# Transformer block with compressed attention, gated convolution mixing and a convolutional feed-forward

A Trainium2 kernel in Tile, and a series of changes to it. Each change is traced through the code, then its result is given.

The kernel projects a normalised 512 x 1024 input, runs causal attention over compressed and full keys with a relative bias, mixes in a gated convolution, and ends with an output projection and a gated convolutional feed-forward. A `Stream` loads each large weight on the Sync queue into one of three `raw` slots, then ScalarE and VectorE or GpSimd split it into a high and a low part in a ring of four tiles (five tiles of `w_o` go to `ph2` instead), which TensorE multiplies into PSUM banks. The negated bias row of each head goes from `vec` through the DRAM tiles `vd` and `vrows` into `U`, where each partition holds the row shifted by its own index. The startup section stands under `tc.manual_schedule()`, and the attention loop draws the remaining projections from a generator between its own steps. Tile tracks the accesses to each tile and places the waits between engines, queues and reused slots.

## The inputs

The reference program's inputs, by name, type and shape:

~~~text
x: float32 [1, 512, 1024]
norm_mix_pre: float32 [1, 1024]
norm_mix_post: float32 [1, 1024]
norm_ffn_pre: float32 [1, 1024]
norm_ffn_post: float32 [1, 1024]
w_in: float32 [1, 1024, 2840]
pe_cmp_k: float32 [1, 32, 64]
pe_cmp_v: float32 [1, 32, 64]
w_cmp_k1: float32 [1, 2048, 256]
w_cmp_k2: float32 [1, 256, 64]
w_cmp_v1: float32 [1, 2048, 256]
w_cmp_v2: float32 [1, 256, 64]
rel_bias: float32 [8, 32]
conv_mix_w: float32 [1, 3, 512]
w_out: float32 [1, 1024, 1024]
w_ffn_up: float32 [1, 1024, 5632]
ffn_conv_w: float32 [1, 3, 5632]
w_ffn_down: float32 [1, 2816, 1024]
~~~

## The kernel

This version passes the check below.

~~~python
import math
from contextlib import ExitStack, nullcontext
import numpy as np
import concourse.bass as bass
import concourse.tile as tile
from concourse import mybir
from concourse._compat import with_exitstack
from concourse.masks import make_identity
F32 = mybir.dt.float32
F32R = mybir.dt.float32r
AF = mybir.ActivationFunctionType
ALU = mybir.AluOpType
AX = mybir.AxisListType
S = 512
D = 1024
P = 128
NT = S // P
KT = D // P
HD = 64
NH = 8
NG = 2
NB = 32
NCMP = 31
DFF = 2816
NF = DFF // P
EPS = 1e-6
BIG = 1e30
ORDER = ("c1 q2:4 h0 q2:4 h1 q3:4 h2 q3:4 h3 g0:4 h4 g0:4 h5 x0:4 h6 x0:4 h7 s b0 "
         "g1 x1 b1 g2 x2 b2 g3 x3 b3")
LOADS = "T0 g w T1 T2 w b T3 T4 T5 w T6 T7", "x0 x1 v x2 x3 s0", "s1"
T_TILES = 20
WARM = 8
def f32(ap):
    return ap.bitcast(F32)
class Stream:
    def __init__(self, tc, nc, raw, ring, items, loads=3, splits=2):
        self.tc, self.nc, self.raw, self.ring, self.items = tc, nc, raw, ring, items
        self.loads, self.splits = loads, splits
        self.raws, self.tiles = [], []
        self.at = 0
        self.early = False
        self.pool_lo = set()
        self.pieces = {}
        self.other = {}
    def _load(self):
        n = len(self.raws)
        src, cols, name = self.items[n][:3]
        t = self.raw.tile([P, 1024], F32, tag="raw", name=f"raw_{name}")
        self.nc.sync.dma_start(t[:, :cols], src)
        self.raws.append(t)
    def _split(self):
        n = len(self.tiles)
        _, cols, name = self.items[n][:3]
        pool, tag, bufs = self.other.get(name, (self.ring, "ring", None))
        t = pool.tile([P, 2, 1024], F32R, tag=tag, bufs=bufs, name=f"w_{name}")
        eng = self.nc.gpsimd if name in self.pool_lo else self.nc.vector
        step = self.pieces.get(name, cols)
        for c in range(0, cols, step):
            cs = slice(c, c + step)
            self.nc.scalar.activation(t[:, 0, cs], self.raws[n][:, cs], AF.Copy)
            eng.tensor_tensor(t[:, 1, cs], self.raws[n][:, cs], f32(t[:, 0, cs]), op=ALU.subtract)
        self.tiles.append(t)
    def ahead(self, splits, loads):
        last = len(self.items)
        while len(self.tiles) < min(self.at + splits, last):
            while len(self.raws) <= len(self.tiles):
                self._load()
            with self.tc.high_priority(30) if self.early else nullcontext():
                self._split()
        while len(self.raws) < min(self.at + loads, last):
            self._load()
    def next(self, ahead=None):
        ahead = self.splits if ahead is None else ahead
        self.ahead(1, 1)
        t = self.tiles[self.at]
        self.at += 1
        self.ahead(ahead, ahead + self.loads)
        return t
@with_exitstack
def block_kernel(ctx: ExitStack, tc: tile.TileContext, a, out):
    nc = tc.nc
    MM = nc.tensor.matmul
    act = nc.scalar.activation
    const = ctx.enter_context(tc.tile_pool(name="const", bufs=1))
    rawp = ctx.enter_context(tc.tile_pool(name="rawp", bufs=3))
    ringp = ctx.enter_context(tc.tile_pool(name="ringp", bufs=4))
    hpool = ctx.enter_context(tc.tile_pool(name="hpool", bufs=1))
    ps = ctx.enter_context(tc.tile_pool(name="ps", bufs=1, space=bass.MemoryType.PSUM))
    dram = ctx.enter_context(tc.tile_pool(name="dram", bufs=1, space=bass.MemoryType.DRAM))
    def bank(tag, bufs, name):
        return ps.tile([P, 512], F32, tag=tag, bufs=bufs, name=name)
    mm_bank = lambda name: bank("mm", 3, name)
    sc_bank = lambda name: bank("sc", 2, name)
    pt_bank = lambda name: bank("pt", 2, name)
    o_bank = lambda name: bank("o", 1, name)
    def split(hi, lo, src):
        act(hi, src, AF.Copy)
        nc.vector.tensor_tensor(lo, src, f32(hi), op=ALU.subtract)
    VK = [0, 2, 5, KT]
    items = [(a["w_v"][:, 280 * VK[n]:280 * VK[n + 1]], 280 * (VK[n + 1] - VK[n]), f"v{n}") for n in range(3)]
    wt = lambda n, name: (a["w_t"][n].rearrange("p k c -> p (k c)"), 1024, name)
    c1 = lambda c: (a["w_c1"][c].rearrange("p l c -> p (l c)"), 1024, f"c1_{c}")
    items += [wt(2, "k0"), wt(3, "k1"), wt(0, "c0"), wt(4, "q0"), wt(5, "q1"), wt(1, "c1")]
    named = {"q2": wt(6, "q2"), "q3": wt(7, "q3")}
    named.update({f"h{c}": c1(c) for c in range(8)})
    named.update({f"{n}{c}": wt(8 + 3 * c + k, f"t{n}{c}") for c in range(4) for k, n in enumerate("gxb")})
    steps = {"s": 1, "q2": 8, "q3": 8, "c1": 8}
    steps.update({f"h{c}": 2 for c in range(8)})
    steps.update({f"{n}{c}": 8 for c in range(4) for n in "gxb"})
    order = []
    for what in ORDER.split():
        name, _, count = what.partition(":")
        order.append((name, int(count) if count else steps[name]))
    assert {n for n, _ in order} == set(steps) and all(sum(c for n, c in order if n == k) == v for k, v in steps.items())
    done_by = lambda names: max(sum(c for _, c in order[:n + 1]) for n, (k, _) in enumerate(order) if k in names)
    PRE1, PRE2, TOTAL = done_by(["q2", "q3", "c1"]), done_by(["s"]), sum(steps.values())
    seen = {"c1"}
    for name, _ in order:
        if name not in seen and name in named:
            items.append(named[name])
            seen.add(name)
    OK = [4, 5, 6, 7, 0, 1, 2, 3]
    items += [(a["w_o"][k * P:(k + 1) * P, :], 1024, f"o{k}") for k in OK]
    UP = [m + h * NF for m in range(NF) for h in range(2)]
    items += [(a["w_u"][m].rearrange("p k c -> p (k c)"), 1024, f"u{m}") for m in UP]
    items += [(a["w_d"][f * P:(f + 1) * P, :], 1024, f"d{f}") for f in range(NF)]
    W = Stream(tc, nc, rawp, ringp, items)
    W.pieces["v0"] = 280
    W.pool_lo |= {f"c1_{c}" for c in range(8)}
    def mm3(dst, wh, wl, xh, xl, first, last):
        MM(dst, wh, xh, start=first, stop=False)
        MM(dst, wh, xl, start=False, stop=False)
        MM(dst, wl, xh, start=False, stop=last)
    opool_cm = tc.tile_pool(name="opool", bufs=2)
    opool = opool_cm.__enter__()
    ph1_cm = tc.tile_pool(name="ph1", bufs=1)
    ph1 = ph1_cm.__enter__()
    def r16(name, dt=F32):
        return ph1.tile([P, 4096], dt, tag="r16", bufs=3, name=name)
    def t2(name):
        return ph1.tile([P, 520], F32, tag="t2", bufs=3, name=name)
    startup = tc.manual_schedule()
    startup.__enter__()
    first = const.tile([P, 1], F32, name="first")
    nc.vector.memset(first, 0.0)
    act(first, first, AF.Exp)
    gT = const.tile([P, KT], F32, name="gT")
    xT = r16("xT").rearrange("p (k s) -> p k s", k=KT)
    xt = r16("xt").rearrange("p (t d) -> p t d", t=NT)
    oh = t2("oh")
    relT = const.tile([NB, NH], F32, name="relT")
    zero = ph1.tile([P, S], F32R, tag="pth", bufs=2, name="zero")
    nc.vector.memset(f32(zero), 0.0)
    wu = mm_bank("wu")
    for n in range(WARM):
        MM(wu, zero[:, :P], zero, start=n == 0, stop=n == WARM - 1)
    vec = t2("vec")
    vbig = ph1.tile([NH, P], F32, tag="gz", bufs=1, name="vbig")
    nc.gpsimd.memset(vbig, BIG)
    vd = dram.tile([NH, 640], F32, name="vd")
    vrows = [dram.tile([P, 4 * 640], F32, name=f"vrows{n}") for n in range(2)]
    def load(what):
        if what == "w":
            W.ahead(0, len(W.raws) + 1)
        elif what == "g":
            nc.sync.dma_start(gT, a["g_mix_pre"])
        elif what == "b":
            nc.sync.dma_start(oh[:NB, :S], a["onehot"])
            nc.sync.dma_start(relT, a["relT"])
        elif what == "v":
            nc.sync.dma_start(vd[:, :S], vec[:NH, :S])
            nc.sync.dma_start(vd[:, S:], vbig)
        elif what[0] == "s":
            n = int(what[1])
            nc.sync.dma_start(vrows[n], bass.AP(tensor=vd.tensor, offset=vd.offset + n * 4 * 640,
                                                ap=[[0, P], [1, 4 * 640]]))
        elif what[0] == "T":
            k = int(what[1])
            nc.sync.dma_start(xT[:, k, :], a["xT"][k * P:(k + 1) * P, :])
        else:
            t = int(what[1])
            nc.sync.dma_start(xt[:, t, :], a["x"][t * P:(t + 1) * P, :])
    for what in LOADS[0].split():
        load(what)
    mhalf = const.tile([P, 1], F32, name="mhalf")
    nc.gpsimd.memset(mhalf, -0.5)
    ident = const.tile([P, P], F32, name="ident")
    make_identity(nc, ident)
    zc = [ph1.tile([P, NH, 32], F32, name=f"zc{n}") for n in range(2)]
    bd = ph1.tile([P, 2, 4, P], F32R, name="bd")
    for z in zc:
        nc.gpsimd.memset(z, 0.0)
    nc.gpsimd.memset(f32(bd), 0.0)
    G = const.tile([P, NT, 24], F32, name="G")
    KC = const.tile([P, 2, NG, 32], F32R, name="KC")
    VC = const.tile([P, NG, 2, HD], F32R, name="VC")
    def rstd_of(ss, name):
        r = const.tile([P, 1], F32, tag="rstd", bufs=4, name=name)
        nc.gpsimd.tensor_scalar(r, ss[:, 0:1], ss[:, 1:2], EPS, op0=ALU.add, op1=ALU.add)
        nc.gpsimd.tensor_tensor(r, r, mhalf, op=ALU.pow)
        return r
    def stat(name):
        return const.tile([P, 2], F32, tag="stat", bufs=8, name=name)
    hT = hpool.tile([P, 2, KT, S], F32R, name="hT", tag="hT")
    def transposed(dst, t, src, name):
        for q in range(2):
            tr = pt_bank(f"tr_{name}_{t}_{q}")
            for k in range(4):
                nc.tensor.transpose(tr[:, k * P:(k + 1) * P],
                                    src[:, (4 * q + k) * P:(4 * q + k + 1) * P], ident)
            ks, tok = slice(4 * q, 4 * q + 4), slice(t * P, (t + 1) * P)
            split(dst[:, 0, ks, tok], dst[:, 1, ks, tok], tr.rearrange("p (k c) -> p k c", k=4))
    V2 = ph1.tile([P, NT, 2, NG, 2, HD], F32R, name="V2")
    R = const.tile([P, 2, NT], F32, name="R")
    Rb = ph1.tile([P, S], F32, name="Rb")
    ones = ph1.tile([P, P], F32, tag="ptl", bufs=2, name="ones")
    nc.gpsimd.memset(ones, 1.0)
    pvs = [o_bank("pv0"), sc_bank("pv1"), sc_bank("pv2"), pt_bank("pv3")]
    wv = []
    for k in range(KT):
        act(hT[:, 0, k, :], xT[:, k, :], AF.Copy, scale=gT[:, k:k + 1])
        nc.vector.scalar_tensor_tensor(hT[:, 1, k, :], xT[:, k, :], gT[:, k:k + 1], f32(hT[:, 0, k, :]),
                                       op0=ALU.mult, op1=ALU.subtract)
        if k == 1:
            pb = mm_bank("pb")
            MM(pb[:NH, :], relT, oh[:NB, :S], start=True, stop=True)
        if k == 3:
            act(vec[:NH, :S], pb[:NH, :], AF.Copy, scale=-1.0)
            for what in LOADS[1].split():
                load(what)
        if k == 6:
            W.ahead(1, 1)
        if k in VK:
            wv.append(W.next(0))
        w, kk = wv[-1], k - VK[len(wv) - 1]
        mv = w[:, :, kk * 280:kk * 280 + 280]
        for t in range(NT):
            pv, tok = pvs[t][:, :280], slice(t * P, (t + 1) * P)
            MM(pv, hT[:, 0, k, tok], mv[:, 0], start=k == 0, stop=False)
            MM(pv, hT[:, 1, k, tok], mv[:, 0], start=False, stop=False)
            MM(pv, hT[:, 0, k, tok], mv[:, 1], start=False, stop=k == KT - 1)
    dgs = ph1.tile([P, S], F32, tag="pth", bufs=2, name="dgs")
    for what in LOADS[2].split():
        load(what)
    def square1(t):
        ss = stat(f"ss_{t}")
        act(xt[:, t, :], xt[:, t, :], AF.Square, scale=1.0 / 32.0, accum_out=ss[:, 0:1])
        nc.gpsimd.tensor_scalar(ss[:, 0:1], ss[:, 0:1], 1.0, EPS, op0=ALU.mult, op1=ALU.add)
        nc.gpsimd.tensor_tensor(R[:, 0, t:t + 1], ss[:, 0:1], mhalf, op=ALU.pow)
        nc.vector.tensor_scalar(dgs[:, t * P:(t + 1) * P], ident, R[:, 0, t:t + 1], None, op0=ALU.mult)
    def proj_steps(p, w, k0=0, k1=KT):
        for k in range(k0, k1):
            c = slice(k * P, (k + 1) * P)
            mm3(p, w[:, 0, c], w[:, 1, c], hT[:, 0, k, :], hT[:, 1, k, :], k == 0, k == KT - 1)
            yield
    def proj(name, ahead=None):
        p = mm_bank(f"pp_{name}")
        for _ in proj_steps(p, W.next(ahead)):
            pass
        return p
    W.ahead(2, 3)
    for t in range(NT):
        square1(t)
    W.ahead(3, 3)
    pk = [proj("k0", 0), proj("k1", 0)]
    pc0 = pt_bank("pp_c0")
    wq = W.next(0)
    W.ahead(1, 2)
    for _ in proj_steps(pc0, wq, 0, 3):
        pass
    prb = mm_bank("prb")
    MM(prb, ones, dgs, start=True, stop=True)
    act(Rb, prb, AF.Copy)
    for _ in proj_steps(pc0, wq, 3, KT):
        pass
    nc.vector.tensor_scalar(R[:, 1], R[:, 0], -1.0, None, op0=ALU.mult)
    U = r16("U").rearrange("p (h u) -> p h u", h=NH)
    for n, v in enumerate(vrows):
        nc.sync.dma_start(U[:, 4 * n:4 * n + 4, :], bass.AP(tensor=v.tensor, offset=v.offset + P - 1,
                                                            ap=[[4 * 640 - 1, P], [640, 4], [1, S]]))
    def v_out(t):
        pv = pvs[t]
        r = R[:, 0, t:t + 1]
        src = pv[:, :256].rearrange("p (b d) -> p b d", d=HD)
        v2 = V2[:, t].rearrange("p b g s d -> p (b g) s d")
        act(v2[:, :, 0, :], src, AF.Copy, scale=r)
        nc.vector.scalar_tensor_tensor(v2[:, :, 1, :], src, r, f32(v2[:, :, 0, :]), op0=ALU.mult, op1=ALU.subtract)
        e = const.tile([P, 24], F32, tag="ge", bufs=2, name=f"ge_{t}")
        act(e, pv[:, 256:280], AF.Exp, scale=R[:, 1, t:t + 1])
        nc.vector.tensor_scalar(e, e, 1.0, None, op0=ALU.add)
        nc.vector.reciprocal(G[:, t, :], e)
    startup.__exit__(None, None, None)
    convw = const.tile([P, 4, 3], F32, name="convw")
    ffnw = const.tile([P, 2 * NF, 3], F32, name="ffnw")
    peT = const.tile([P, 2, 16], F32, name="peT")
    nc.sync.dma_start(peT, a["pe"])
    nc.sync.dma_start(convw, a["conv_w"])
    nc.sync.dma_start(ffnw, a["ffn_w"])
    rmask = const.tile([P, 1], F32, name="rmask")
    nc.gpsimd.memset(rmask, 1.0)
    nc.gpsimd.memset(rmask[:NCMP], 0.0)
    def normed(p, name):
        t = t2(name)[:, :S]
        nc.vector.tensor_tensor(t, p, Rb, op=ALU.mult)
        return t
    KK = r16("KK", F32R).rearrange("p (g s j b c) -> p g s j b c", g=NG, s=2, j=NT, b=2)
    for b in range(2):
        t = normed(pk[b], f"kt{b}")
        for g in range(NG):
            own = slice(g * HD, (g + 1) * HD)
            oth = slice((1 - g) * HD, (2 - g) * HD)
            src = t[own, :].rearrange("p (j c) -> p j c", j=NT)
            split(KK[own, g, 0, :, b, :], KK[own, g, 1, :, b, :], src)
            nc.sync.dma_start(f32(KK[oth, g, :, :, b, :]), f32(KK[own, g, :, :, b, :]))
    for t in range(NT):
        v_out(t)
    Q2 = r16("Q2", F32R).rearrange("p (h t) -> p h t", h=NH)
    def queries(qa, p):
        p = normed(p, f"qt{qa}")
        for e in range(2):
            own = slice(e * HD, (e + 1) * HD)
            oth = slice((1 - e) * HD, (2 - e) * HD)
            h = 2 * qa + e
            act(Q2[own, h, :], p[own, :], AF.Copy, scale=-0.125)
            nc.vector.scalar_tensor_tensor(Q2[oth, h, :], p[own, :], -0.125, f32(Q2[own, h, :]),
                                           op0=ALU.mult, op1=ALU.subtract)
    X = opool.tile([P, 16, 2, 2, NG, 32], F32R, tag="o16", name="X")
    nc.vector.memset(f32(X[:, :, :, :, :, NCMP:]), 0.0)
    def blocks(kv, p):
        p = normed(p, f"ct{kv}")
        for lh in range(2):
            x32 = ph1.tile([P, 8, NG, 32], F32, tag="t2", bufs=3, name=f"x32_{kv}_{lh}")
            for lp in range(2):
                for g in range(NG):
                    src = p[g * HD:(g + 1) * HD, :]
                    v = bass.AP(tensor=src.tensor, offset=src.offset + lp + 16 * lh,
                                ap=[src.ap[0], [2, 8], [16, NCMP]])
                    pev = peT[lp * HD:(lp + 1) * HD, kv, lh * 8:lh * 8 + 8]
                    nc.vector.tensor_tensor(
                        x32[lp * HD:(lp + 1) * HD, :, g, :NCMP], v,
                        pev[:, :, None].to_broadcast([HD, 8, NCMP]), op=ALU.add)
            ls = slice(lh * 8, lh * 8 + 8)
            split(X[:, ls, kv, 0, :, :NCMP], X[:, ls, kv, 1, :, :NCMP], x32[:, :, :, :NCMP])
    blocks(0, pc0)
    for qa in range(2):
        queries(qa, proj(f"q{qa}"))
    phs = {}
    def hidden_steps(c):
        if c == 0:
            phs[0] = mm_bank("ph")
        w = W.next()
        for l in range(2):
            l2 = 2 * c + l
            for kv in range(2):
                xs = X[:, l2, kv].rearrange("p s g n -> p (s g n)")
                for s in range(2):
                    cc = slice(l * 512 + kv * 256, l * 512 + kv * 256 + 256)
                    MM(phs[0][:, kv * 256:kv * 256 + 256], xs, w[:, s, cc],
                       start=l2 == 0 and kv == 0 and s == 0, stop=l2 == 15 and kv == 1 and s == 1)
            yield
    def second_layer():
        w2 = ph1.tile([P, 2, 2, HD], F32, tag="gz", bufs=1, name="w2")
        nc.sync.dma_start(w2, a["w_c2"])
        ph = phs[0]
        g1 = t2("g1")
        act(g1[:HD, :S], ph[HD:, :], AF.Copy)
        nc.vector.tensor_tensor(g1[:HD, :S], ph[:HD, :], g1[:HD, :S], op=ALU.add)
        act(g1[:HD, :S], g1[:HD, :S], AF.Gelu_apprx_tanh)
        pg = pt_bank("pg")
        for n in range(4):
            nc.tensor.transpose(pg[:, n * HD:(n + 1) * HD], g1[:HD, n * P:(n + 1) * P], ident[:HD, :HD])
        GT = ph1.tile([P, 2, HD], F32, tag="t2", bufs=3, name="GT")
        GV = ph1.tile([P, 2, NG, 4, 32], F32, tag="t2", bufs=3, name="GV")
        pgv = pg[:, :256].rearrange("p (v f c) -> p v f c", v=2, f=2)
        nc.vector.tensor_copy(GT, pgv[:, 0])
        for g in range(NG):
            nc.vector.tensor_copy(GV[:, :, g], pgv[:, 1, :, None, 32 * g:32 * g + 32].to_broadcast([P, 2, 4, 32]))
        pc = pt_bank("pc")
        for hf in range(2):
            MM(pc[:HD, :HD], w2[:, hf, 0, :], GT[:, hf, :], start=hf == 0, stop=hf == 1)
        split(KC[:HD, 0], KC[:HD, 1], pc[:HD, :HD].rearrange("p (g n) -> p g n", g=NG))
        nc.sync.dma_start(f32(KC[HD:]), f32(KC[:HD]))
        for g in range(NG):
            pvc = pt_bank(f"pvc{g}")
            for hf in range(2):
                MM(pvc[:, :HD], GV[:, hf, g].rearrange("p r n -> p (r n)"), w2[:, hf, 1, :],
                   start=hf == 0, stop=hf == 1)
            split(VC[:, g, 0, :], VC[:, g, 1, :], pvc[:, :HD])
    def c1_steps():
        p = mm_bank("pp_c1")
        yield from proj_steps(p, W.next())
        blocks(1, p)
    def q_steps(qa):
        p = mm_bank(f"pp_q{qa}")
        yield from proj_steps(p, W.next())
        queries(qa, p)
    def s_steps():
        second_layer()
        yield
    oTc = opool.tile([P, 2, 4, S], F32R, tag="o16", name="oTc")
    oTn = opool.tile([P, 2, 4, S], F32R, tag="o16", name="oTn")
    cz, ct = {}, {}
    def g_steps(c):
        p = mm_bank(f"pcg{c}")
        yield from proj_steps(p, W.next())
        z = cz[c] = t2(f"cz{c}")
        nc.vector.tensor_tensor(z[:, 2:S + 2], p, Rb, op=ALU.mult)
        nc.gpsimd.memset(z[:, :2], 0.0)
    def x_steps(c):
        p = mm_bank(f"pxt{c}")
        yield from proj_steps(p, W.next())
        z = cz[c]
        nc.vector.tensor_tensor(z[:, 2:S + 2], p, z[:, 2:S + 2], op=ALU.mult)
        nc.gpsimd.tensor_tensor(z[:, 2:S + 2], z[:, 2:S + 2], Rb, op=ALU.mult)
        t = ct[c] = t2(f"ct{c}")[:, :S]
        nc.gpsimd.tensor_scalar(t, z[:, 2:S + 2], convw[:, c, 2:3], 1.0, op0=ALU.mult, op1=ALU.mult)
        for tap in (1, 0):
            nc.vector.scalar_tensor_tensor(t, z[:, tap:S + tap], convw[:, c, tap:tap + 1], t,
                                           op0=ALU.mult, op1=ALU.add)
        nc.gpsimd.tensor_tensor(t, t, Rb, op=ALU.mult)
    def b_steps(c):
        p = mm_bank(f"pbg{c}")
        yield from proj_steps(p, W.next())
        nc.vector.tensor_tensor(ct[c], p, ct[c], op=ALU.mult)
        split(oTc[:, 0, c, :], oTc[:, 1, c, :], ct[c])
    kinds = {"q": q_steps, "h": hidden_steps, "g": g_steps, "x": x_steps, "b": b_steps}
    def work():
        live = {}
        for name, count in order:
            if name not in live:
                live[name] = (c1_steps() if name == "c1" else s_steps() if name == "s"
                              else kinds[name[0]](int(name[1:])))
            left[name] = left.get(name, steps[name]) - count
            for _ in range(count):
                next(live[name])
                yield
            if not left[name]:
                next(live[name], None)
    left = {}
    filler = work()
    def fill(n):
        for _ in range(n):
            next(filler, None)
    zs, pcs = {}, {}
    def compressed_scores(i):
        pcs[i] = sc_bank(f"pcs{i}")
        pcv = pcs[i].rearrange("p (h s n) -> p h s n", h=NH, s=2)
        for h in range(NH):
            MM(pcv[:, h], Q2[:, h, i * P:(i + 1) * P], KC[:, :, h // 4, :],
               start=True, stop=True)
    def compressed_softmax(i):
        nv = 8 * i + 7
        z = zs[i] = zc[i % 2]
        if i < 2:
            nc.gpsimd.memset(z[:, :, nv:], 0.0)
        pcv = pcs[i].rearrange("p (h s n) -> p h s n", h=NH, s=2)
        zv = z[:, :, :nv]
        u0 = 384 - P * i + 31
        uv = U[:, :, u0:u0 + 16 * (nv - 1) + 1:16]
        nc.vector.tensor_tensor(zv, pcv[:, :, 0, :nv], uv, op=ALU.add)
        nc.vector.tensor_tensor(zv, pcv[:, :, 1, :nv], zv, op=ALU.add)
        m = const.tile([P, NH], F32, tag="cm", bufs=2, name=f"cm{i}")
        nc.vector.tensor_reduce(m, zv, axis=AX.X, op=ALU.min)
        nc.vector.tensor_tensor(zv, zv, m[:, :, None].to_broadcast([P, NH, nv]), op=ALU.subtract)
        act(zv, zv, AF.Exp, scale=-1.0)
        sm = const.tile([P, NH], F32, tag="csm", bufs=2, name=f"csm{i}")
        nc.vector.tensor_reduce(sm, zv, axis=AX.X, op=ALU.add)
        nc.vector.reciprocal(sm, sm)
        gv = G[:, i, :].rearrange("p (h b) -> p h b", b=3)[:, :, 0]
        nc.vector.tensor_tensor(sm, sm, gv, op=ALU.mult)
        if i == 0:
            nc.vector.tensor_scalar(sm, sm, rmask, None, op0=ALU.mult)
        nc.vector.tensor_tensor(zv, zv, sm[:, :, None].to_broadcast([P, NH, nv]), op=ALU.mult)
    class Part:
        def __init__(self, i, g, bs):
            self.i, self.g, self.bs, self.n = i, g, bs, f"{i}{g}{bs[0]}"
            self.p, self.nk = {}, P * (i + 1)
            nb = len(bs)
            self.sums = const.tile([P, 4, nb], F32, tag=f"sums{nb}", bufs=2, name=f"sums{self.n}")
            self.mins = const.tile([P, 4, nb], F32, tag=f"mins{nb}", bufs=2, name=f"mins{self.n}")
        def score(self, r):
            i, g, nk = self.i, self.g, self.nk
            h = 4 * g + r
            q = Q2[:, h, i * P:(i + 1) * P]
            sc = sc_bank(f"sc{self.n}{r}")
            p = self.p[r] = ph1.tile([P, S], F32, tag="P", bufs=8, name=f"P{self.n}{r}")
            n = nk * len(self.bs)
            for s in range(2):
                k = KK[:, g, s, :i + 1, self.bs[0], :] if i else KK[:, g, s, 0].rearrange("p b c -> p (b c)")
                MM(sc[:, :n], q, k, start=s == 0, stop=s == 1)
            for b in range(len(self.bs)):
                v = p[:, b * nk:(b + 1) * nk]
                m = self.mins[:, r, b:b + 1]
                nc.vector.tensor_tensor_reduce(v, sc[:, b * nk:(b + 1) * nk], U[:, h, 384 - P * i:S], 1.0, 3e38,
                                               ALU.add, ALU.min, m)
                act(v, v, AF.Exp, bias=m, scale=-1.0, accum_out=self.sums[:, r, b:b + 1])
        def scale(self, r0=0, r1=4):
            i, g, nk, bs = self.i, self.g, self.nk, self.bs
            sums = self.sums[:, r0:r1]
            nc.vector.reciprocal(sums, sums)
            gv = G[:, i, 12 * g:12 * g + 12].rearrange("p (r b) -> p r b", b=3)
            nc.vector.tensor_tensor(sums, sums, gv[:, r0:r1, 1 + bs[0]:2 + bs[-1]], op=ALU.mult)
            for r in range(r0, r1):
                for b in range(len(bs)):
                    v = self.p[r][:, b * nk:(b + 1) * nk]
                    if r == 0:
                        nc.gpsimd.tensor_scalar(v, v, self.sums[:, r, b:b + 1], 1.0, op0=ALU.mult, op1=ALU.mult)
                    else:
                        act(v, v, AF.Copy, scale=self.sums[:, r, b:b + 1])
        def chunks(self):
            return [(b, j) for b in range(len(self.bs)) for j in range(self.i + 1)]
        def turn(self, b, j):
            tr = pt_bank(f"tr{self.n}{b}{j}")
            c0 = b * self.nk + j * P
            for r in range(4):
                nc.tensor.transpose(tr[:, r * P:(r + 1) * P], self.p[r][:, c0:c0 + P], ident)
            pth = ph1.tile([P, S], F32R, tag="pth", bufs=2, name=f"pth{self.n}{b}{j}")
            ptl = ph1.tile([P, S], F32R, tag="ptl", bufs=2, name=f"ptl{self.n}{b}{j}")
            split(pth, ptl, tr)
            return pth, ptl
        def pv(self, o, b, j, pt, first):
            v = V2[:, j, self.bs[b], self.g].rearrange("p s d -> p (s d)")
            MM(o, v, pt[0], start=first, stop=False)
            MM(o, v, pt[1], start=False, stop=False)
    def compressed_turn(i, g):
        tr = pt_bank(f"trc{i}{g}")
        nc.tensor.transpose(tr[:, :P], zs[i][:, 4 * g:4 * g + 4, :].rearrange("p r n -> p (r n)"), ident)
        if i == 0:
            for r in range(4):
                rows = slice(32 * r, 32 * r + 32)
                split(bd[rows, 0, r, :], bd[rows, 1, r, :], tr[rows, :P])
            return
        zt = ph1.tile([P, 2, P], F32R, tag="gz", bufs=1, name=f"zt{i}{g}")
        split(zt[:, 0, :], zt[:, 1, :], tr[:, :P])
        for r in range(4):
            rows = slice(32 * r, 32 * r + 32)
            nc.sync.dma_start(f32(bd[rows, :, r, :]), f32(zt[rows]))
    def compressed_pv(o, g):
        vc = VC[:, g].rearrange("p s d -> p (s d)")
        for s in range(2):
            MM(o, vc, bd[:, s].rearrange("p r c -> p (r c)"), start=False, stop=s == 1)
    def finish(o, i, g):
        tok = slice(i * P, (i + 1) * P)
        t = t2(f"olo{i}{g}")
        act(t[:HD, :S], o[HD:, :], AF.Copy)
        ov = o[:HD, :].rearrange("p (k e c) -> p k e c", e=2, c=P)
        tv = t[:HD, :S].rearrange("p (k e c) -> p k e c", e=2, c=P)
        f = ph1.tile([P, 2, P], F32, tag="gz", bufs=1, name=f"fin{i}{g}")
        for e in range(2):
            nc.vector.tensor_tensor(f[e * HD:(e + 1) * HD], ov[:, :, e, :], tv[:, :, e, :], op=ALU.add)
        split(oTn[:, 0, 2 * g:2 * g + 2, tok], oTn[:, 1, 2 * g:2 * g + 2, tok], f)
    parts = []
    for i in range(NT - 1, -1, -1):
        for g in range(NG):
            parts += [(i, g, (0, 1))] if i == 0 else [(i, g, (0,)), (i, g, (1,))]
    nsteps = len(parts)
    W.early = True
    cur = Part(*parts[0])
    for r in range(4):
        cur.score(r)
        if r % 2:
            cur.scale(r - 1, r + 1)
    o = None
    done = 0
    for n, (i, g, bs) in enumerate(parts):
        nxt = Part(*parts[n + 1]) if n + 1 < nsteps else None
        first, last = bs[0] == 0, bs[-1] == 1
        if n < 2:
            want = (PRE1, PRE2)[n]
        else:
            want = PRE2 + int((TOTAL - PRE2) * ((n - 1) / (nsteps - 2)) ** 1.3)
        inner = int((want - done) * 0.6) if n != 1 else 0
        fill(want - done - inner)
        done = want
        if n == 1:
            compressed_scores(i)
            compressed_softmax(i)
        if first:
            o = o_bank(f"o{i}{g}")
        if last and g == 1 and i:
            compressed_scores(i - 1)
            compressed_softmax(i - 1)
        todo = cur.chunks()
        pend = None
        for m in range(max(4, len(todo))):
            share = inner * (m + 1) // 4 - inner * m // 4 if m < 4 else 0
            if nxt and m < 4:
                nxt.score(m)
                fill(share // 2)
                share -= share // 2
                if m % 2:
                    nxt.scale(m - 1, m + 1)
            pt = None
            if m < len(todo):
                pt = cur.turn(*todo[m])
                if m == 0 and (first if n > 1 else last):
                    compressed_turn(i, g)
            fill(share)
            if pend:
                cur.pv(o, *pend, first and pend[:2] == todo[0])
            pend = (*todo[m], pt) if pt else None
        if pend:
            cur.pv(o, *pend, first and pend[:2] == todo[0])
        if last:
            compressed_pv(o, g)
            finish(o, i, g)
        cur = nxt
    fill(1000)
    ph1_cm.__exit__(None, None, None)
    late = ctx.enter_context(tc.tile_pool(name="late", bufs=1, reuse_waits="tile", side="right"))
    x1 = late.tile([P, NT, D], F32, name="x1")
    h2T = hpool.tile([P, 2, KT, S], F32R, tag="hT", name="h2T")
    LAST_O, LAST = 5, 3
    def token_major(w_tiles, ys, acts, on_half, on_tile, order):
        for t in range(NT):
            for hf in range(2):
                for w, k in zip(w_tiles, order):
                    one(ys[t, hf], acts, w, k, t, hf, False, k == order[-1])
                on_half(t, hf)
            on_tile(t)
    def one(y, acts, w, k, t, hf, first, last):
        oh_, ol_ = acts(k, t)
        cs = slice(hf * 512, (hf + 1) * 512)
        MM(y, oh_, w[:, 0, cs], start=first, stop=False)
        MM(y, ol_, w[:, 0, cs], start=False, stop=False)
        MM(y, oh_, w[:, 1, cs], start=False, stop=last)
    with tc.tile_pool(name="ph2", bufs=1, reuse_waits="tile") as ph2:
        g1t = ph2.tile([P, D], F32, name="g1t")
        g2t = ph2.tile([P, D], F32, name="g2t")
        nc.sync.dma_start(g1t, a["g_mix_post"].broadcast_to([P, D]))
        nc.sync.dma_start(g2t, a["g_ffn_pre"].broadcast_to([P, D]))
        nc.sync.dma_start(x1, a["x"].rearrange("(t p) d -> p t d", p=P))
        for k in OK[-LAST_O:]:
            W.other[f"o{k}"] = (ph2, "wl", LAST_O)
        def oacts(k, t):
            o_ = oTn if k < 4 else oTc
            tok = slice(t * P, (t + 1) * P)
            return o_[:, 0, k % 4, tok], o_[:, 1, k % 4, tok]
        banks = {(0, 0): pt_bank, (0, 1): pt_bank, (1, 0): mm_bank, (1, 1): mm_bank,
                 (2, 0): mm_bank, (2, 1): o_bank, (3, 0): sc_bank, (3, 1): sc_bank}
        sweep = [(1, 0), (1, 1), (2, 0), (3, 0), (3, 1), (0, 0), (0, 1), (2, 1)]
        ys = {th: banks[th](f"y{th[0]}{th[1]}") for th in sweep}
        for n, k in enumerate(OK[:-LAST_O]):
            w = W.next()
            for th in sweep:
                one(ys[th], oacts, w, k, *th, n == 0, False)
        ssq, tts = {}, {}
        def half_done(t, hf):
            if hf == 0:
                ssq[t] = stat(f"ssy{t}")
                tts[t] = ph2.tile([P, D], F32, tag="tt", bufs=3, name=f"tt{t}")
            cs = slice(hf * 512, (hf + 1) * 512)
            junk = ph2.tile([P, S], F32, tag="junk", bufs=2, name=f"jk{t}{hf}")
            act(junk, ys[t, hf], AF.Square, scale=1.0 / 32.0, accum_out=ssq[t][:, hf:hf + 1])
            nc.vector.tensor_tensor(tts[t][:, cs], ys[t, hf], g1t[:, cs], op=ALU.mult)
            if hf == 0 and t >= 2:
                transposed(h2T, t - 2, tts[t - 2], "h2")
        def tile_done(t):
            r = rstd_of(ssq[t], f"rsy{t}")
            s2 = stat(f"ss2_{t}")
            for hf in range(2):
                cs = slice(hf * 512, (hf + 1) * 512)
                nc.vector.scalar_tensor_tensor(x1[:, t, cs], tts[t][:, cs], r, x1[:, t, cs],
                                               op0=ALU.mult, op1=ALU.add)
                act(tts[t][:, cs], x1[:, t, cs], AF.Square, scale=1.0 / 32.0, accum_out=s2[:, hf:hf + 1])
            r = rstd_of(s2, f"rs2_{t}")
            nc.vector.scalar_tensor_tensor(tts[t], x1[:, t, :], r, g2t, op0=ALU.mult, op1=ALU.mult)
        W.ahead(LAST_O + 2, LAST_O + 3)
        wl = [W.next(2) for _ in range(LAST_O)]
        token_major(wl, ys, oacts, half_done, tile_done, OK[-LAST_O:])
        def up_mm(pu, w, cols):
            for k in range(KT):
                c = slice(k * P, (k + 1) * P)
                mm3(pu[:, cols], w[:, 0, c], w[:, 1, c], h2T[:, 0, k, cols], h2T[:, 1, k, cols],
                    k == 0, k == KT - 1)
        early = []
        W.ahead(3, 6)
        for n in range(4):
            w = W.next(max(3 - n, 1))
            pu = (mm_bank if n < 3 else o_bank)(f"pu{n}")
            up_mm(pu, w, slice(0, 256))
            early.append((w, pu))
            if n in (1, 2):
                transposed(h2T, n + 1, tts[n + 1], "h2")
        for w, pu in early:
            up_mm(pu, w, slice(256, 512))
    opool_cm.__exit__(None, None, None)
    ph3 = ctx.enter_context(tc.tile_pool(name="ph3", bufs=1, reuse_waits="tile"))
    aT = ph3.tile([P, NF, 2, S], F32R, name="aT")
    def cv(name):
        return ph3.tile([P, S], F32, tag="cv", bufs=6, name=name)
    def up_conv(m, pu):
        t = cv(f"cv{m}")
        act(t, pu, AF.Copy, scale=ffnw[:, m, 2:3])
        nc.vector.scalar_tensor_tensor(t[:, 1:], pu[:, :S - 1], ffnw[:, m, 1:2], t[:, 1:], op0=ALU.mult, op1=ALU.add)
        nc.vector.scalar_tensor_tensor(t[:, 2:], pu[:, :S - 2], ffnw[:, m, 0:1], t[:, 2:], op0=ALU.mult, op1=ALU.add)
        return t
    ts = {}
    for n, m in enumerate(UP):
        if n < len(early):
            pu = early[n][1]
        else:
            w = W.next()
            pu = mm_bank(f"pu{n}")
            up_mm(pu, w, slice(0, S))
        ts[m] = up_conv(m, pu)
        if m >= NF:
            f = m - NF
            tg, tu = ts[f], ts[m]
            act(tg, tg, AF.Gelu_apprx_tanh)
            nc.vector.tensor_tensor(tg, tg, tu, op=ALU.mult)
            split(aT[:, f, 0, :], aT[:, f, 1, :], tg)
    def dacts(f, t):
        tok = slice(t * P, (t + 1) * P)
        return aT[:, f, 0, tok], aT[:, f, 1, tok]
    banks = {(0, 0): pt_bank, (0, 1): pt_bank, (1, 0): o_bank, (1, 1): sc_bank,
             (2, 0): sc_bank, (2, 1): mm_bank, (3, 0): mm_bank, (3, 1): mm_bank}
    ys = {th: banks[th](f"z{th[0]}{th[1]}") for th in banks}
    for f in range(NF - LAST):
        w = W.next()
        for th in banks:
            one(ys[th], dacts, w, f, *th, f == 0, False)
    gpo = ph3.tile([P, D], F32, name="gpo")
    nc.sync.dma_start(gpo, a["g_ffn_post"].broadcast_to([P, D]))
    fin = {}
    def half_done(t, hf):
        if hf == 0:
            fin[t] = stat(f"ssz{t}")
        junk, tt = cv(f"jz{t}{hf}"), cv(f"tz{t}{hf}")
        act(junk, ys[t, hf], AF.Square, scale=1.0 / 32.0, accum_out=fin[t][:, hf:hf + 1])
        nc.vector.tensor_tensor(tt, ys[t, hf], gpo[:, hf * 512:(hf + 1) * 512], op=ALU.mult)
        fin[t, hf] = tt
    def tile_done(t):
        r = rstd_of(fin[t], f"rsz{t}")
        for hf in range(2):
            cs = slice(hf * 512, (hf + 1) * 512)
            nc.vector.scalar_tensor_tensor(fin[t, hf], fin[t, hf], r, x1[:, t, cs], op0=ALU.mult, op1=ALU.add)
            nc.sync.dma_start(out[t * P:(t + 1) * P, cs], fin[t, hf])
    wl = [W.next(1) for _ in range(LAST)]
    token_major(wl, ys, dacts, half_done, tile_done, list(range(NF - LAST, NF)))
def _bucket_onehot():
    d = np.arange(S)
    df = np.maximum(d, 1).astype(np.float32)
    large = 16 + (np.log(df / np.float32(16)) / np.float32(math.log(8.0)) * np.float32(16)).astype(np.int32)
    bucket = np.where(d < 16, d, np.minimum(large, NB - 1))
    m = np.zeros((NB, S), np.float32)
    m[bucket, S - 1 - d] = 1.0
    return m
def _layout(i):
    w = i["w_in"][0]
    def cols(c0, n=P):
        return w[:, c0:c0 + n].reshape(KT, P, n).transpose(1, 0, 2)
    order = [512, 640, 768, 1024] + [P * q for q in range(4)]
    for c in range(4):
        order += [1816 + P * c, 2328 + P * c, 1304 + P * c]
    w_v = np.concatenate([cols(896), cols(1152, 152)], axis=2).reshape(P, KT * 280)
    c1 = np.stack([i["w_cmp_k1"][0].reshape(16, P, 256), i["w_cmp_v1"][0].reshape(16, P, 256)], axis=2)
    c2 = np.stack([i["w_cmp_k2"][0].reshape(2, P, HD), i["w_cmp_v2"][0].reshape(2, P, HD)], axis=2)
    pe = np.stack([i["pe_cmp_k"][0].reshape(16, P).T, i["pe_cmp_v"][0].reshape(16, P).T], axis=1)
    arrays = {
        "x": i["x"][0],
        "xT": i["x"][0].T,
        "g_mix_pre": i["norm_mix_pre"][0].reshape(KT, P).T, "g_mix_post": i["norm_mix_post"],
        "g_ffn_pre": i["norm_ffn_pre"], "g_ffn_post": i["norm_ffn_post"],
        "w_t": np.stack([cols(c) for c in order]),
        "w_v": w_v,
        "w_c1": c1.reshape(8, 2, P, 512).transpose(0, 2, 1, 3),
        "w_c2": c2.transpose(1, 0, 2, 3),
        "pe": pe,
        "relT": i["rel_bias"].T,
        "onehot": _bucket_onehot(),
        "conv_w": i["conv_mix_w"][0].reshape(3, 4, P).transpose(2, 1, 0),
        "ffn_w": i["ffn_conv_w"][0].reshape(3, 2 * NF, P).transpose(2, 1, 0),
        "w_o": i["w_out"][0],
        "w_u": i["w_ffn_up"][0].reshape(KT, P, 2 * NF, P).transpose(2, 1, 0, 3),
        "w_d": i["w_ffn_down"][0],
    }
    return {k: np.ascontiguousarray(v) for k, v in arrays.items()}
def kernel(**inputs):
    import concourse.bacc as bacc
    from concourse.bass_utils import run_bass_kernel_spmd
    arrays = _layout({k: np.asarray(v) for k, v in inputs.items()})
    nc = bacc.Bacc("TRN2", target_bir_lowering=False, num_devices=1)
    a = {k: nc.dram_tensor(f"in_{k}", v.shape, mybir.dt.from_np(v.dtype), kind="ExternalInput").ap()
         for k, v in arrays.items()}
    out = nc.dram_tensor("out_0", (S, D), F32, kind="ExternalOutput").ap()
    with tile.TileContext(nc) as tc:
        block_kernel(tc, a, out)
    r = run_bass_kernel_spmd(nc, [{f"in_{k}": v for k, v in arrays.items()}], core_ids=[0])
    return r.results[0]["out_0"].reshape(1, S, D)
~~~

## The check

Each version is built for the chip and then run in the instruction-level simulator with its race detector on. The run must end, and the outputs must be finite and agree with the reference within bounds. A version can fail by a data race (a PSUM bank conflict among them), a semaphore race, a deadlock, NaN or inf, wrong values, a read of memory that it has not written, or a refusal by the build. The simulator fills memory that was never written with NaN and refuses most reads of bytes that still belong to an earlier tile. Tile gives a tile its slot at its first write; tiles of one tag take their slots in the order in which the code first writes them, while other ready work may be reordered; a deadlock over slots is found when the kernel is built.

## Change 1, to the kernel above

~~~diff
--- before.py
+++ after.py
@@ -113,8 +113,8 @@
         order.append((name, int(count) if count else steps[name]))
     assert {n for n, _ in order} == set(steps) and all(sum(c for n, c in order if n == k) == v for k, v in steps.items())
     done_by = lambda names: max(sum(c for _, c in order[:n + 1]) for n, (k, _) in enumerate(order) if k in names)
-    PRE1, PRE2, TOTAL = done_by(["q2", "q3", "c1"]), done_by(["s"]), sum(steps.values())
-    seen = {"c1"}
+    PRE1, PRE2, TOTAL = done_by(["q2", "q3", "c0", "c1"]), done_by(["s"]), sum(steps.values())
+    seen = {"c0", "c1"}
     for name, _ in order:
         if name not in seen and name in named:
             items.append(named[name])
@@ -124,7 +124,7 @@
     UP = [m + h * NF for m in range(NF) for h in range(2)]
     items += [(a["w_u"][m].rearrange("p k c -> p (k c)"), 1024, f"u{m}") for m in UP]
     items += [(a["w_d"][f * P:(f + 1) * P, :], 1024, f"d{f}") for f in range(NF)]
-    W = Stream(tc, nc, rawp, ringp, items)
+    W = Stream(tc, nc, rawp, ringp, items, loads=0)
     W.pieces["v0"] = 280
     W.pool_lo |= {f"c1_{c}" for c in range(8)}
     def mm3(dst, wh, wl, xh, xl, first, last):
@@ -141,9 +141,6 @@
         return ph1.tile([P, 520], F32, tag="t2", bufs=3, name=name)
     startup = tc.manual_schedule()
     startup.__enter__()
-    first = const.tile([P, 1], F32, name="first")
-    nc.vector.memset(first, 0.0)
-    act(first, first, AF.Exp)
     gT = const.tile([P, KT], F32, name="gT")
     xT = r16("xT").rearrange("p (k s) -> p k s", k=KT)
     xt = r16("xt").rearrange("p (t d) -> p t d", t=NT)
~~~

The change adds c0 to the names behind PRE1 and seen, builds the Stream with loads=0, and removes the first tile with its Exp. Two things are to be checked: whether items still lists the weights in the order in which W.next() consumes them, and whether every raw tile is loaded, in a free slot of rawp, before _split reads it.

`done_by` tests `k in names` against the entries of `order`, and ORDER holds no c0, so PRE1 still ends at the second `q3:4`: 8 + 4 + 2 + 4 + 2 + 4 + 2 + 4 = 30. `seen` only holds back names that are in both `order` and `named`; c0 is in neither, because `wt(0, "c0")` stands in the fixed list. `items` therefore keeps its order, which is the order in which the code before the attention loop, then `work()`, then the loops after it call `W.next()`.

In `ahead`, `while len(self.raws) <= len(self.tiles):` loads raw n before `_split` reads it, whatever `loads` is. With `loads=0`, `next` loads nothing beyond its splits. The three `w` entries fill three empty slots, and the furthest explicit call, `W.ahead(3, 6)`, goes three past the splits. Raw n thus follows split n - 3 in the code, so at most two earlier raws are still unsplit there, and `rawp` has three slots.

Only its own memset and Exp touched `first`. The Trainium skill's page "ScalarE: Activation LUTs" says the compiler back end places a table load before each activation that needs one.

Verdict: it passes the check.

Result: the version passed the check.

## Change 2, to the kernel above

~~~diff
--- before.py
+++ after.py
@@ -124,7 +124,7 @@
     UP = [m + h * NF for m in range(NF) for h in range(2)]
     items += [(a["w_u"][m].rearrange("p k c -> p (k c)"), 1024, f"u{m}") for m in UP]
     items += [(a["w_d"][f * P:(f + 1) * P, :], 1024, f"d{f}") for f in range(NF)]
-    W = Stream(tc, nc, rawp, ringp, items)
+    W = Stream(tc, nc, rawp, ringp, items, loads=0)
     W.pieces["v0"] = 280
     W.pool_lo |= {f"c1_{c}" for c in range(8)}
     def mm3(dst, wh, wl, xh, xl, first, last):
@@ -158,7 +158,6 @@
     vbig = ph1.tile([NH, P], F32, tag="gz", bufs=1, name="vbig")
     nc.gpsimd.memset(vbig, BIG)
     vd = dram.tile([NH, 640], F32, name="vd")
-    vrows = [dram.tile([P, 4 * 640], F32, name=f"vrows{n}") for n in range(2)]
     def load(what):
         if what == "w":
             W.ahead(0, len(W.raws) + 1)
@@ -168,12 +167,8 @@
             nc.sync.dma_start(oh[:NB, :S], a["onehot"])
             nc.sync.dma_start(relT, a["relT"])
         elif what == "v":
-            nc.sync.dma_start(vd[:, :S], vec[:NH, :S])
-            nc.sync.dma_start(vd[:, S:], vbig)
-        elif what[0] == "s":
-            n = int(what[1])
-            nc.sync.dma_start(vrows[n], bass.AP(tensor=vd.tensor, offset=vd.offset + n * 4 * 640,
-                                                ap=[[0, P], [1, 4 * 640]]))
+            nc.sync.dma_start(vd[:, P - 1:P - 1 + S], vec[:NH, :S])
+            nc.sync.dma_start(vd[:, :P - 1], vbig[:, :P - 1])
         elif what[0] == "T":
             k = int(what[1])
             nc.sync.dma_start(xT[:, k, :], a["xT"][k * P:(k + 1) * P, :])
@@ -240,8 +235,6 @@
             MM(pv, hT[:, 1, k, tok], mv[:, 0], start=False, stop=False)
             MM(pv, hT[:, 0, k, tok], mv[:, 1], start=False, stop=k == KT - 1)
     dgs = ph1.tile([P, S], F32, tag="pth", bufs=2, name="dgs")
-    for what in LOADS[2].split():
-        load(what)
     def square1(t):
         ss = stat(f"ss_{t}")
         act(xt[:, t, :], xt[:, t, :], AF.Square, scale=1.0 / 32.0, accum_out=ss[:, 0:1])
@@ -258,26 +251,32 @@
         for _ in proj_steps(p, W.next(ahead)):
             pass
         return p
-    W.ahead(2, 3)
     for t in range(NT):
         square1(t)
-    W.ahead(3, 3)
-    pk = [proj("k0", 0), proj("k1", 0)]
-    pc0 = pt_bank("pp_c0")
+    W.ahead(3, 4)
+    pk = [proj("k0", 0), mm_bank("pp_k1")]
     wq = W.next(0)
-    W.ahead(1, 2)
-    for _ in proj_steps(pc0, wq, 0, 3):
+    for _ in proj_steps(pk[1], wq, 0, 3):
         pass
     prb = mm_bank("prb")
     MM(prb, ones, dgs, start=True, stop=True)
     act(Rb, prb, AF.Copy)
-    for _ in proj_steps(pc0, wq, 3, KT):
+    for _ in proj_steps(pk[1], wq, 3, KT):
+        pass
+    pc0 = pt_bank("pp_c0")
+    W.loads = 3
+    wq = W.next(0)
+    W.ahead(1, 2)
+    for _ in proj_steps(pc0, wq):
         pass
     nc.vector.tensor_scalar(R[:, 1], R[:, 0], -1.0, None, op0=ALU.mult)
-    U = r16("U").rearrange("p (h u) -> p h u", h=NH)
-    for n, v in enumerate(vrows):
-        nc.sync.dma_start(U[:, 4 * n:4 * n + 4, :], bass.AP(tensor=v.tensor, offset=v.offset + P - 1,
-                                                            ap=[[4 * 640 - 1, P], [640, 4], [1, S]]))
+    UR = r16("UR").rearrange("p (h u) -> p h u", h=NH)
+    for n in range(2):
+        nc.sync.dma_start(UR[:, 4 * n:4 * n + 4, :], bass.AP(tensor=vd.tensor, offset=vd.offset + n * 4 * 640,
+                                                             ap=[[1, P], [640, 4], [1, S]]))
+    def bias(h, u, n, step=1):
+        v = UR[:, h, S - 1 - u]
+        return bass.AP(tensor=v.tensor, offset=v.offset, ap=[*v.ap, [-step, n]])
     def v_out(t):
         pv = pvs[t]
         r = R[:, 0, t:t + 1]
@@ -456,7 +455,7 @@
         pcv = pcs[i].rearrange("p (h s n) -> p h s n", h=NH, s=2)
         zv = z[:, :, :nv]
         u0 = 384 - P * i + 31
-        uv = U[:, :, u0:u0 + 16 * (nv - 1) + 1:16]
+        uv = bias(slice(None), u0, nv, 16)
         nc.vector.tensor_tensor(zv, pcv[:, :, 0, :nv], uv, op=ALU.add)
         nc.vector.tensor_tensor(zv, pcv[:, :, 1, :nv], zv, op=ALU.add)
         m = const.tile([P, NH], F32, tag="cm", bufs=2, name=f"cm{i}")
@@ -491,7 +490,7 @@
             for b in range(len(self.bs)):
                 v = p[:, b * nk:(b + 1) * nk]
                 m = self.mins[:, r, b:b + 1]
-                nc.vector.tensor_tensor_reduce(v, sc[:, b * nk:(b + 1) * nk], U[:, h, 384 - P * i:S], 1.0, 3e38,
+                nc.vector.tensor_tensor_reduce(v, sc[:, b * nk:(b + 1) * nk], bias(h, 384 - P * i, nk), 1.0, 3e38,
                                                ALU.add, ALU.min, m)
                 act(v, v, AF.Exp, bias=m, scale=-1.0, accum_out=self.sums[:, r, b:b + 1])
         def scale(self, r0=0, r1=4):
@@ -744,7 +743,7 @@
     large = 16 + (np.log(df / np.float32(16)) / np.float32(math.log(8.0)) * np.float32(16)).astype(np.int32)
     bucket = np.where(d < 16, d, np.minimum(large, NB - 1))
     m = np.zeros((NB, S), np.float32)
-    m[bucket, S - 1 - d] = 1.0
+    m[bucket, d] = 1.0
     return m
 def _layout(i):
     w = i["w_in"][0]
~~~

The change drops vrows, reads UR directly from a re-laid vd through reversed bias views, flips the one-hot, and reorders the startup projections with loads=0 until pc0. Two things are to be checked: whether bias yields the values U held, using only written columns of vd, and whether each name still in LOADS[1] reaches a branch of load that leaves xt right for square1.

`m[bucket, d] = 1.0` makes column d of `vec` the negated bias at distance d. `vd` holds BIG in columns 0 to 126 and `vec` in 127 to 638. The source pattern `[[1, P], [640, 4], [1, S]]` gives `UR[p, h, c]` = `vd[h, p + c]`, whose largest column is 127 + 511 = 638, so the unwritten column 639 is never read. `bias` starts at c = 511 - u: distance p + 384 - u, BIG where that is negative, exactly what `U[p, h, u]` held. Its steps of -1 or -16 end at 511 - (384 - 128i) - (128i + 127) = 0 and 96 + 128i - 16(8i + 6) = 0, inside the head's row.

In LOADS[1], x0 to x3 and v have their branches; s0 falls to the last `else` and copies the same x rows into `xt[:, 0, :]` again, before `square1(0)`, in an order Tile tracks.

In the reordered startup `W.ahead(3, 4)` splits k1 and c0 and loads raw 6 after split 3. `W.loads = 3` then lets `W.next(0)` load raws 7 and 8, after splits 4 and 5.

Verdict: it passes the check.

Result: the version passed the check.

## Change 3, on top of change 2

~~~diff
--- before.py
+++ after.py
@@ -27,7 +27,7 @@
 BIG = 1e30
 ORDER = ("c1 q2:4 h0 q2:4 h1 q3:4 h2 q3:4 h3 g0:4 h4 g0:4 h5 x0:4 h6 x0:4 h7 s b0 "
          "g1 x1 b1 g2 x2 b2 g3 x3 b3")
-LOADS = "T0 g w T1 T2 w b T3 T4 T5 w T6 T7", "x0 x1 v x2 x3 s0", "s1"
+LOADS = "T0 g w T1 T2 w b T3 T4 T5 w T6 T7 w", "x0 x1 v x2 x3 w"
 T_TILES = 20
 WARM = 8
 def f32(ap):
~~~

The change appends a fourth w to the first LOADS string, replaces s0 with w in the second, and drops the third string. Two things are to be checked: whether the fourth raw tile can get one of rawp's three slots at its place in the manual schedule, and whether every remaining use of LOADS finds its string and each name its intended branch of load.

The first three `w` entries fill the three raw slots with v0, v1 and v2. The fourth, last in its string, loads k0 and waits for v0's split at k == 0. That split needs T0, g and the first `w`, all ahead of it on the Sync queue, and an empty ring slot. Engines run separate instruction streams (the Trainium skill, "Trainium Architecture — The Big Picture"), so ScalarE and VectorE reach that split while Sync waits, and no circle closes.

The LOADS[2] loop is already absent from the version it starts from, so two strings serve both uses. Every name now has its own branch; no s0 remains.

The `w` in LOADS[1] runs with `at` = 2 and four raws, so `W.ahead(0, 5)` loads up to 2 + 5 = 7: raws 4, 5 and 6. They wait for the splits of v1 (k == 2), v2 (k == 5) and k0 (k == 6). Those need raws 1 to 3 and the T loads, all issued earlier, and ring tiles 1 to 3 of four fresh slots. All three waits end.

Verdict: it passes the check.

Result: the version passed the check.

## Change 4, to the kernel above

~~~diff
--- before.py
+++ after.py
@@ -180,8 +180,15 @@
         else:
             t = int(what[1])
             nc.sync.dma_start(xt[:, t, :], a["x"][t * P:(t + 1) * P, :])
+    W.queue = nc.scalar
     for what in LOADS[0].split():
         load(what)
+    W.queue = nc.sync
+    for what in LOADS[1].split():
+        load(what)
+    first = const.tile([P, 1], F32, name="first")
+    nc.vector.memset(first, 0.0)
+    act(first, first, AF.Exp)
     mhalf = const.tile([P, 1], F32, name="mhalf")
     nc.gpsimd.memset(mhalf, -0.5)
     ident = const.tile([P, P], F32, name="ident")
@@ -221,12 +228,12 @@
         act(hT[:, 0, k, :], xT[:, k, :], AF.Copy, scale=gT[:, k:k + 1])
         nc.vector.scalar_tensor_tensor(hT[:, 1, k, :], xT[:, k, :], gT[:, k:k + 1], f32(hT[:, 0, k, :]),
                                        op0=ALU.mult, op1=ALU.subtract)
-        if k == 1:
+        if k == 3:
             pb = mm_bank("pb")
             MM(pb[:NH, :], relT, oh[:NB, :S], start=True, stop=True)
-        if k == 3:
+        if k == 4:
             act(vec[:NH, :S], pb[:NH, :], AF.Copy, scale=-1.0)
-            for what in LOADS[1].split():
+            for what in LOADS[2].split():
                 load(what)
         if k == 6:
             W.ahead(1, 1)
@@ -240,8 +247,6 @@
             MM(pv, hT[:, 1, k, tok], mv[:, 0], start=False, stop=False)
             MM(pv, hT[:, 0, k, tok], mv[:, 1], start=False, stop=k == KT - 1)
     dgs = ph1.tile([P, S], F32, tag="pth", bufs=2, name="dgs")
-    for what in LOADS[2].split():
-        load(what)
     def square1(t):
         ss = stat(f"ss_{t}")
         act(xt[:, t, :], xt[:, t, :], AF.Square, scale=1.0 / 32.0, accum_out=ss[:, 0:1])
~~~

The change sets W.queue around the LOADS[0] loop, issues LOADS[1] right after it and LOADS[2] at k == 4, moves pb to k == 3, and adds another first tile with an Exp. Two things are to be checked: whether the added first tile can take its tag's slot in const, and whether vec is written before load("v") copies it into vd.

Both `first` tiles come from `const`, where `bufs=1` and the shared `name="first"` give them one slot. The earlier tile has two accesses, its memset and its in-place Exp, and both precede the new memset in the code. Once that Exp has finished the slot is released, and nothing in it depends on the new tile. The added tile gets its slot. `W.queue` changes nothing, since `_load` names `self.nc.sync` itself.

`LOADS[1]` is "x0 x1 v x2 x3 s0", and its loop now stands right after the LOADS[0] loop, before the k loop begins. Its third entry issues `nc.sync.dma_start(vd[:, :S], vec[:NH, :S])`. The only writer of `vec` is `act(vec[:NH, :S], pb[:NH, :], AF.Copy, scale=-1.0)`, which the diff moves to k == 4, behind the `pb` matmul at k == 3. At the DMA no write of `vec` exists to wait on; the later activation can only be ordered after the read. The DMA reads 8 x 512 elements that nothing has written, and s0 and s1 would spread them into vrows.

Verdict: it reads memory that it has not written, or goes out of bounds.

Result: the version read memory that it had not written, or went out of bounds.

~~~text
RuntimeError: Attempt to read data for sbuf tensor vec_99 (id: 13) accessed memory that's uninitialized
~~~
